# A change to a kernel

A Trainium2 kernel in raw Bass. Each change is traced through the code before it is run; then its result is given, and at the end why.

## The inputs

From the reference program:

~~~python
D_MODEL = 1024
BATCH = 1
SEQ = 256
DEPTH = 2
GRID_W = 64
N_MIXERS = 2
NA_HEADS = 16
NA_HEAD_DIM = D_MODEL // NA_HEADS
NA_KH = 8
NA_KW = 16
DA_HEADS = 8
DA_HEAD_DIM = D_MODEL // (2 * DA_HEADS)
Q_BLOCK = 128
T5_BUCKETS = 32
T5_MAX_DIST = 128
D_FF = 2816
CONV_WIDTH = 3
PLE_DIM = 256
N_NORMS = 5
N_A_LAYERS = (DEPTH + 1) // 2
N_B_LAYERS = DEPTH // 2
EPS = 1e-6
DEPTH_2 = 1
HG_HEADS = 4
HG_KDIM = 128
HG_VDIM = 128
HG_FDIM = HG_HEADS * HG_KDIM
HG_WIDTH = HG_HEADS * HG_VDIM
CHUNK = 64
MLA_HEADS = 4
Q_LORA = 256
KV_LORA = 128
NOPE_DIM = 128
ROPE_DIM = 64
V_DIM = 128
QK_DIM = NOPE_DIM + ROPE_DIM
MLA_WIDTH = MLA_HEADS * V_DIM
QBLOCK = 128
ROPE_THETA = 10000.0
MIX_WIDTH = HG_WIDTH + MLA_WIDTH
IN_SIZES = (HG_FDIM, HG_FDIM, HG_WIDTH, HG_WIDTH, Q_LORA, KV_LORA, ROPE_DIM)
IN_WIDTH = sum(IN_SIZES)
_drawn_inputs = setup_inputs
def setup_inputs(seed=0):
    out = dict(first_inputs(seed))
    for name, value in second_inputs(seed + 1).items():
        if name != "x":
            out[name + "_2"] = value
    return out
def setup_inputs(seed=0):
    import zlib
    import numpy as np
    out = dict(_drawn_inputs(seed))
    spreads = {}
    factors = {'ffn_conv_b': 3.507,
     'ln_ffn1_2': 8.0,
     'ln_mix_2': 6.291,
     'hg_out_norm_2': 26.36,
     'q_a_norm_2': 8.0,
     'kv_a_norm_2': 24.4,
     'ln_ffn2_2': 27.742,
     'ln_ple_2': 64.0,
     'ln_final_2': 8.238,
     'p_2': 3.441,
     'w_ple_gate_2': 5.162,
     'w_ple_proj_2': 3.444}
    for name, (base, spread) in spreads.items():
        noise = np.random.default_rng([zlib.crc32(name.encode()), seed]).standard_normal(out[name].shape)
        drawn = base * np.exp(spread * noise) if base else spread * noise
        out[name] = __import__('jax').numpy.asarray(drawn.astype(out[name].dtype))
    for name, factor in factors.items():
        out[name] = (out[name] * factor).astype(out[name].dtype)
    return out
~~~

## The kernel

This version passes the check below. Parts that the changes do not touch are left out, as marked.

~~~python
from contextlib import ExitStack
import math
import numpy as np
import concourse.bass as bass
from concourse import mybir
ALU = mybir.AluOpType
ACT = mybir.ActivationFunctionType
F32 = mybir.dt.float32
F32R = mybir.dt.float32r
I32 = mybir.dt.int32
AX = mybir.AxisListType
P = 128
S = 256
T = S // P
D = 1024
KT = D // P
BANK = 512
F = 2816
FT = F // P
# ... lines 20 to 23 left out
SLAB = 2048
RAW = 3
RING = 5
WORK = 4
# ... lines 28 to 46 left out
COLUMN_SLABS = {0: [0, 1, 4, 5, 8, 9, 10, 11], 3: [2, 3, 4, 5, 8, 9, 10, 11]}
# ... lines 48 to 52 left out
def plan(w):
    slabs = []
    G = {}
    H = {}
    B = {}
# ... lines 58 to 60 left out
    E = {}
    cols = [0, 0]
    X = {}
    ACC = {}
    def stage(name, groups, steps=()):
        G[name] = count["g"]
# ... lines 67 to 75 left out
    def add(src, k, n, key):
# ... lines 77 to 105 left out
        X[name] = count["x"]
    for t in range(T):
        event(f"pre0.{t}", 1, None, 2, 2)
    for ph, kind in enumerate(PHASES):
# ... lines 110 to 115 left out
        B[ph] = len(slabs)
        if kind in ("na", "da"):
# ... lines 118 to 147 left out
        elif kind in ("ffn", "glu"):
# ... lines 149 to 225 left out
        if kind in ("na", "da"):
# ... lines 227 to 234 left out
def two_blocks(nc, w, out):
    slabs, G, H, B, EV, E, X, ACC, FREE, n_cols = plan(w)
    n_slabs = len(slabs)
    ctx = ExitStack()
    with ctx:
# ... lines 240 to 243 left out
        acc = ctx.enter_context(nc.psum_tensor("acc", [P, 4, BANK], F32))
        work = ctx.enter_context(nc.psum_tensor("work", [P, WORK, BANK], F32))
        raw = sb("raw", [P, RAW, SLAB])
        w_hi = sb("w_hi", [P, RING, SLAB], F32R)
        w_lo = sb("w_lo", [P, RING, SLAB], F32R)
# ... lines 249 to 251 left out
        hT_both = sb("hT_both", [P, KT, 2, S], F32R)
        hT_hi, hT_lo = hT_both[:, :, 0, :], hT_both[:, :, 1, :]
# ... lines 254 to 285 left out
        qT, kT, vtok = z(0, 2048, (KT, S)), z(2048, 4096, (KT, S)), z(4096, 6144, (T, D))
# ... lines 287 to 289 left out
        cbuf, glu, hid32 = z(0, 512, (2, S)), z(512, 1024, (2, S)), z(1024, 1536, (2, S))
# ... lines 291 to 313 left out
        hi_done, lo_done = sem("hi_done"), sem("lo_done")
# ... lines 315 to 317 left out
        bank_free = [sem(f"bank_free{i}") for i in range(WORK)]
# ... lines 319 to 346 left out
        sems = {"used": used, "down": down_done, "acc": acc_full, "gate": gate_full}
        def full(eng, g):
            eng.wait_ge(bank_full[g % WORK], g // WORK + 1)
        def evacuated(eng, g):
# ... lines 351 to 353 left out
            else:
                eng.wait_ge(bank_free[g % WORK], n)
        def open_bank(pe, g):
            if g >= WORK:
                evacuated(pe, g - WORK)
            return work[:, g % WORK, :]
# ... lines 360 to 369 left out
        def ple_next(ph):
            return PHASES[ph + 1] == "ple"
# ... lines 372 to 379 left out
        def backwards(ap):
            step, n = ap.ap[-1]
# ... lines 382 to 384 left out
        def bank(g, a=None):
            v = work[:, g % WORK, :]
            return v if a is None else v.rearrange("p (a b) -> p a b", a=a)
# ... lines 388 to 430 left out
        def _(sp):
# ... lines 432 to 434 left out
            for n, (src, k, c, _) in enumerate(slabs):
                if n == RAW:
                    tap_rows(sp)
                if n >= RAW:
                    sp.wait_ge(lo_done, n - RAW + 1)
# ... lines 440 to 447 left out
        def _(pool):
# ... lines 449 to 497 left out
            pool.wait_ge(hi_done, 2)
# ... lines 499 to 578 left out
        def _(act):
            fed = [0]
            def feed(upto):
                while fed[0] < min(upto, n_slabs):
                    n = fed[0]
                    act.wait_ge(landed[n % RAW], 16 * (n // RAW + 1))
                    if n >= RING:
                        released(act, n - RING)
                    size = slabs[n][1] * slabs[n][2]
                    act.activation(w_hi[:, n % RING, 0:size], raw[:, n % RAW, 0:size], ACT.Copy).then_inc(hi_done, 1)
                    fed[0] += 1
            def square_sum(junk, v, col, scale=1.0):
                act.activation(junk, v, ACT.Square, scale=scale, accum_out=ssq[:, col:col + 1]).then_inc(sq_done, 1)
            def split(dst, src, scale=1.0):
                act.activation(dst, src, ACT.Copy, scale=scale).then_inc(part_hi, 1)
            def tile_parts(ph, t, steps=range(8)):
                if ph < 10:
                    for i in steps:
                        if i >= 2:
                            act.wait_ge(part_ready, H[f"n{ph}.{t}"] - 8 + i - 1)
                        elif (ph, t) in ACC_TURN:
                            act.wait_ge(turn_full, 2 * ACC_TURN.index((ph, t)) + i + 1)
                        else:
                            full(act, G[f"n{ph}.{t}"] + i)
                        k = split_order(ph)[i]
                        split(hT_hi[:, k, t * P:(t + 1) * P], turned_block(ph, t, i), gains_of(ph, k))
            def pre(ph, t, qs=None):
                quarters = ph and PHASES[ph - 1] == "ple" and t == 1
                for q in range(3 if quarters else 2) if qs is None else qs:
                    if q == 1 and quarters:
                        act.wait_ge(x_quarter, ple_index(ph - 1) + 1)
                    elif ph:
                        act.wait_ge(x_ready, 4 * (ph - 1) + 2 * t + min(q, 1) + 1)
                    elif q == 0:
                        act.wait_ge(x_loaded[t], 16)
                    cs = slice(256 + q * 256, 512 + q * 256) if q and quarters else slice(q * 512, (q + 1) * 512)
                    square_sum((pp if ph == 10 else xn)[:, t, cs], x[:, t, cs], E[f"pre{ph}.{t}"][1] + q, 1.0 / 32)
            def post(ph, t, qs=range(2)):
                for q in qs:
                    if ph in ACC:
                        act.wait_ge(acc_full, ACC[ph] + 2 * t + q + 1)
                    else:
                        act.wait_ge(down_done, B[f"down{ph}"] + FT - 1 + 2 * t + q)
# ... lines 622 to 627 left out
            def gates(ph, n):
# ... lines 629 to 631 left out
                dst, src = gate_piece(n)
                act.activation(dst, src, ACT.Sigmoid, scale=rstd[:, c:c + 1]).then_inc(sig_done, 1)
# ... lines 634 to 653 left out
            def gated_end(ph):
# ... lines 655 to 657 left out
                b = B[ph] + 1
                gates(ph, 1)
                pre(ph + 1, 0)
# ... lines 661 to 664 left out
                pre(ph + 1, 1, (0,))
# ... lines 666 to 668 left out
                pre(ph + 1, 1, (1, 2))
# ... lines 670 to 672 left out
            def gated_end_unscaled(ph):
                b = B[ph] + 1
# ... lines 675 to 677 left out
                tile_parts(ph + 1, 0, range(6))
                gates(ph, 3)
# ... lines 680 to 688 stand in the diff
                feed(b + 7)
                tile_parts(8, 0)
                pre(8, 0)
                pre(8, 1)
                tile_parts(8, 1)
            def evac(g, dst, src, func=ACT.Copy):
                full(act, g)
                act.activation(dst, src, func).then_inc(bank_free[g % WORK], 1)
# ... lines 697 to 704 left out
            def weights_turned(ph, u):
                if ph == 0:
                    if 0 < u < 7:
                        full(act, G[f"V0.{u - 1}"])
                    for j in range(2):
                        dst = pts[:, j, :] if u < 7 else sc[:, j, :]
                        evac(G[f"T0.{u}"] + j, dst, bank(G[f"T0.{u}"] + j))
# ... lines 712 to 716 left out
            def head_squares(ph, u):
# ... lines 718 to 724 left out
                act.activation(bass.AP(o.tensor, o.offset, [o.ap[0], [-D, 2], [1, P]]), bank(g)[:, 0:S]
                               .rearrange("p (a b) -> p a b", a=2), ACT.Copy).then_inc(bank_free[g % WORK], 1)
            def output_parts(ph, q):
                hi = aux_hi if q == 0 else hT_hi
                for j in range(2):
                    for t in range(T):
                        src, ks, tile = output_half(ph, q, t, j)
                        if j == 0:
                            full(act, G[f"o{ph}.{q}"] + t)
# ... lines 734 to 736 left out
            def columns_out(ph, n):
                g, f = G[f"c{ph}.{n}"], n // 4 * 2 + n % 2
                if n // 2 % 2 == 0:
                    evac(g, backwards(qT[:, f, :].rearrange("p (t c) -> p t c", t=T)),
                         bank(g)[:, 0:S].rearrange("p (t c) -> p t c", t=T))
                else:
                    evac(g, kT[:, f, :], bank(g)[:, 0:S])
            def values_out(ph, half, t):
                g = G[f"v{ph}.{half}.{t}"]
# ... lines 746 to 753 stand in the diff
                unit_exps(0, 1)
                weights_turned(0, 0)
# ... lines 756 to 769 stand in the diff
                weights_turned(0, 2)
# ... lines 771 to 792 stand in the diff
                unit_exps(0, 7)
                weights_turned(0, 6)
# ... lines 795 to 798 left out
            def attention3():
                b = B[3]
# ... lines 801 to 820 stand in the diff
                unit_exps(3, 2)
                head_squares(3, 1)
                unit_exps(3, 3)
                values_out(3, 1, 0)
                weights_turned(3, 2)
                feed(b + 10)
# ... lines 827 to 849 stand in the diff
                unit_exps(3, 6)
                unit_exps(3, 7)
# ... lines 852 to 861 left out
            def weights_turned7(u):
                if u >= 2:
                    full(act, G[f"V7.{u - 2}"])
                g = G[f"T7.{u}"]
                evac(g, pts7[:, u % 2, :].rearrange("p (a b) -> p a b", a=4), bank(g, 4))
            def ffn(ph, kind):
                b, c0, d0 = B[ph], B[f"tiles{ph}"], B[f"down{ph}"]
                feed(b + 3)
                for c in range(FT):
                    j, g = c // 2, up_bank(ph, c)
                    if c == EARLY_UP and ple_next(ph):
                        full(act, G[f"pT{ph + 1}"])
# ... lines 874 to 876 left out
                    if c % 2 == 0:
                        feed(b + 3 * j + (3 if c or kind == "glu" else 4))
                    elif c < FT - 1:
                        feed(b + 3 * j + 5)
                    act.wait_ge(conv_done, c0 + c + 1)
                    if kind == "ffn":
                        act.activation(glu[:, c % 2, :], cbuf[:, c % 2, :], ACT.Gelu_apprx_tanh).then_inc(act_done, 1)
# ... lines 884 to 890 stand in the diff
                        act.wait_ge(down_done, d0 + c - 1)
                    act.wait_ge(hid_done, c0 + c + 1)
# ... lines 893 to 895 left out
                    elif c == FT - 1:
# ... lines 897 to 901 left out
                if ple_next(ph):
# ... lines 903 to 922 left out
            def gains(src, n):
                act.dma_start(gb[:, 0:n], bass.AP(src.tensor, src.offset, [[0, P], [1, n]])).then_inc(gb_loaded, 16)
            def mixer(b):
# ... lines 926 to 932 left out
                def forget(t):
# ... lines 934 to 936 left out
                    act.activation(kin[:, t, :], bank(g), ACT.Sigmoid, scale=-1.0).then_inc(bank_free[g % WORK], 1)
# ... lines 938 to 1033 left out
            act.dma_start(z(11864, 12120), bass.AP(w["da_lambda"].tensor, 0, [[0, P], [1, 256]])).then_inc(lam_loaded, 16)
# ... lines 1035 to 1074 left out
        def _(dve):
# ... lines 1076 to 1080 left out
            def feed(upto):
                while fed[0] < min(upto, n_slabs):
                    n = fed[0]
                    dve.wait_ge(hi_done, n + 1)
                    size = slabs[n][1] * slabs[n][2]
                    dve.tensor_tensor(w_lo[:, n % RING, 0:size], raw[:, n % RAW, 0:size],
                                      w_hi[:, n % RING, 0:size].bitcast(F32), ALU.subtract).then_inc(lo_done, 1)
                    fed[0] += 1
            def feed_half(i):
                n = fed[0]
                half = slices(slabs[n][1] * slabs[n][2] // 2)[i]
                dve.wait_ge(hi_done, n + 1)
                ins = dve.tensor_tensor(w_lo[:, n % RING, half], raw[:, n % RAW, half],
                                        w_hi[:, n % RING, half].bitcast(F32), ALU.subtract)
                if i == 1:
                    ins.then_inc(lo_done, 1)
# ... lines 1097 to 1107 left out
            def tile_parts(ph, t, steps=range(8)):
                if ph < 10:
                    for i in steps:
                        k, tile = split_order(ph)[i], slice(t * P, (t + 1) * P)
                        split(hT_lo[:, k, tile], turned_block(ph, t, i), hT_hi[:, k, tile],
                              H[f"n{ph}.{t}"] - 8 + i + 1, gains_of(ph, k))
            def normed(ph, t):
                if f"n{ph}.{t}" in X:
                    i, c = E[f"pre{ph}.{t}"]
                    dve.wait_ge(rstd_done, i + 1)
                    for q in range(2):
                        half = slice(q * 512, (q + 1) * 512)
                        dve.tensor_scalar(xn[:, t, half], x[:, t, half], rstd[:, c:c + 1], None, ALU.mult)\
                            .then_inc(xn_ready, 1)
# ... lines 1122 to 1138 left out
            def post_added(ph, t):
                i, c = E[f"post{ph}.{t}"]
                dve.wait_ge(rstd_done, i + 1)
                for q in range(2):
                    half = slice(q * 512, (q + 1) * 512)
                    dve.scalar_tensor_tensor(out=x[:, t, half], in0=xn[:, t, half], scalar=rstd[:, c:c + 1],
                                             in1=x[:, t, half], op0=ALU.mult, op1=ALU.add).then_inc(x_ready, 1)
# ... lines 1146 to 1148 left out
            def add_gated(ph, n):
# ... lines 1150 to 1152 left out
                dve.tensor_tensor(x[:, t, c], x[:, t, c], xn[:, t, c], ALU.add)\
                    .then_inc(x_quarter if n == 3 else x_ready, 1)
            def add(t, q):
                dve.wait_ge(acc_full, ACC[7] + 2 * t + q + 1)
                xv = x[:, t, q * 512:(q + 1) * 512]
                dve.tensor_tensor(xv, acc[:, 2 * t + q, :], xv, ALU.add).then_inc(x_ready, 1)
            def attention_end(ph):
                b = B[f"wo{ph}"]
# ... lines 1161 to 1165 left out
                tile_parts(ph + 1, 0, range(4))
                post_scaled(ph, 1, (1,))
# ... lines 1168 to 1176 stand in the diff
                dve.wait_ge(gb_loaded, 16 * 6)
                for q in range(2):
# ... lines 1179 to 1187 left out
            def gated_end_unscaled(ph):
                b = B[ph] + 1
# ... lines 1190 to 1236 left out
            def expand(u):
                dve.wait_ge(rpb_loaded, 32 if u < 4 else 64)
                if u == 0:
                    dve.wait_ge(wmask_ready, 1)
                src = rpb[:, 2 * (u % 4) * 219:]
                dst = bias[:, 2 * (u % 2):2 * (u % 2) + 2, :]
                dve.tensor_tensor(dst.rearrange("p h (s c) -> p h s c", s=6),
                                  bass.AP(src.tensor, src.offset, [src.ap[0], [219, 2], [RPB_W, 6], [1, 64]]),
                                  bass.AP(wmask[:, :].tensor, wmask[:, :].offset,
                                          [wmask[:, :].ap[0], [0, 2], [0, 6], [1, 64]]), ALU.add).then_inc(table_ready, 1)
            def scores(ph, u):
# ... lines 1248 to 1260 left out
                dve.tensor_reduce(stat[:, u % 4, 0:4], sc[:, slot:slot + 2, :].rearrange("p s (a b) -> p (s a) b", a=2),
                                  AX.X, ALU.max, negate=True).then_inc(max_done, 1)
# ... lines 1263 to 1273 left out
            def output(u):
# ... lines 1275 to 1277 left out
                full(dve, g)
                o, v, r = xn[:, 1, u * P:(u + 1) * P], bank(g), rinv[:, u % 4, :]
                dve.tensor_tensor(bass.AP(o.tensor, o.offset, [o.ap[0], [-D, 2], [64, 2], [1, 64]]),
                                  bass.AP(v.tensor, v.offset, [v.ap[0], [64, 2], [P, 2], [1, 64]]),
                                  bass.AP(r.tensor, r.offset, [r.ap[0], [1, 2], [2, 2], [0, 64]]), ALU.mult)\
                    .then_inc(bank_free[g % WORK], 1)
# ... lines 1284 to 1293 left out
            def output_parts(ph, q):
                hi, lo = (aux_hi, aux_lo) if q == 0 else (hT_hi, hT_lo)
                for j in range(2):
                    for t in range(T):
# ... lines 1298 to 1306 stand in the diff
                taps_out()
                feed(b + 4)
                scores(0, 1)
                expand(2)
                feed(b + 5)
# ... lines 1312 to 1319 stand in the diff
                expand(4)
                scores(0, 3)
# ... lines 1322 to 1336 stand in the diff
                output(4)
                scores(0, 7)
                feed(b + 16)
# ... lines 1340 to 1342 left out
                output(7)
                output_parts(0, 1)
                feed(b + 19)
# ... lines 1346 to 1355 stand in the diff
                scores(3, 3)
                weights(3, 2)
# ... lines 1358 to 1371 stand in the diff
                scores(3, 7)
                weights(3, 6)
# ... lines 1374 to 1378 left out
            def scores7(u):
                u0 = units_before[7]
                dve.wait_ge(s_full, u0 + u + 1)
                dve.scalar_tensor_tensor(out=sc7[:, u, :].rearrange("p (a b) -> p a b", a=2),
                                         in0=acc[:, u, :].rearrange("p (a b) -> p a b", a=2), scalar=QK ** -0.5,
                                         in1=window2(causal[:, :]), op0=ALU.mult, op1=ALU.add).then_inc(s_free, 1)
                dve.wait_ge(s_free, u0 + u + 1)
                dve.tensor_reduce(stat[:, u % 4, 0:2], sc7[:, u, :].rearrange("p (a b) -> p a b", a=2),
                                  AX.X, ALU.max, negate=True).then_inc(max_done, 1)
            def output7(u):
# ... lines 1389 to 1391 left out
                full(dve, g)
# ... lines 1393 to 1396 left out
                ins.then_inc(bank_free[g % WORK], 1)
# ... lines 1398 to 1410 left out
            def ffn(ph, kind):
# ... lines 1412 to 1417 left out
                for c in range(FT):
# ... lines 1419 to 1423 left out
                    dve.tensor_reduce(src, bank(g).rearrange("p (e s) -> p s e", e=2), AX.X, ALU.add)\
                        .then_inc(bank_free[g % WORK], 1)
# ... lines 1426 to 1431 left out
                    else:
                        link(scaled)
                        dst = cbuf[:, c % 2, :]
# ... lines 1435 to 1438 left out
                        dve.scalar_tensor_tensor(out=dst[:, 0:S - 1], in0=src[:, 1:S], scalar=tap[2],
                                                 in1=dst[:, 0:S - 1], op0=ALU.mult, op1=ALU.add).then_inc(conv_done, 1)
# ... lines 1441 to 1448 left out
                    dve.tensor_reduce(hid, bank(g + 1).rearrange("p (e s) -> p s e", e=2), AX.X, ALU.add)\
                        .then_inc(bank_free[(g + 1) % WORK], 1)
                    evacuated(dve, g + 1)
                    dve.wait_ge(act_done, c0 + c + 1)
                    dve.tensor_tensor(hid, glu[:, c % 2, :], hid, ALU.mult).then_inc(hid_done, 1)
# ... lines 1454 to 1457 left out
                    if c == FT - 1:
                        feed(b + 3 * j + (6 if ple_next(ph) else 5))
                    if kind == "glu" and c == 2:
                        for t in range(T):
                            i, r = E[f"pre{ph}.{t}"]
# ... lines 1463 to 1468 left out
                if ple_next(ph):
                    feed(nb + 2)
                def added(t):
                    for q in range(2):
                        dve.wait_ge(down_done, d0 + FT - 1 + 2 * t + q)
                        xv = x[:, t, q * 512:(q + 1) * 512]
                        dve.scalar_tensor_tensor(out=xv, in0=acc[:, 2 * t + q, :], scalar=half_r[:, t:t + 1], in1=xv,
                                                 op0=ALU.mult, op1=ALU.add).then_inc(x_ready, 1)
                if kind == "ffn":
                    post(ph, 0)
                    post_scaled(ph, 1)
                    tile_parts(ph + 1, 0, range(4))
                    post_added(ph, 1)
                    tile_parts(ph + 1, 0, range(4, 8))
                else:
                    added(0)
                    added(1)
                    normed(ph + 1, 0)
                    tile_parts(ph + 1, 0)
                    normed(ph + 1, 1)
                if ple_next(ph):
                    feed(nb + 5)
                    tile_parts(ph + 1, 1)
            def mixer(b):
                def latents(t):
# ... lines 1494 to 1497 left out
                    dve.tensor_scalar(cn[:, t, QLORA:384], bank(g)[:, QLORA:384], rstd[:, c:c + 1], None, ALU.mult)\
                        .then_inc(bank_free[g % WORK], 1)
                def forget(t):
                    dve.wait_ge(f_sig, t + 1)
                    link(dve.tensor_tensor(lg[:, t, :], lg[:, t, :], lbr[:, 1, :], ALU.mult))
                    link(dve.tensor_tensor(lg[:, t, :], lg[:, t, :], lbr[:, 0, :], ALU.add))
# ... lines 1504 to 1530 left out
                def gather(i):
                    for q in range(2):
# ... lines 1533 to 1537 left out
                        dve.copy_predicated(A[:, 4 * q:4 * q + 4, :], bass.AP(m.tensor, m.offset, [m.ap[0], [0, 4], [1, P]]),
                                            bank(g, 4)).then_inc(bank_free[g % WORK], 1)
# ... lines 1540 to 1598 left out
                def gated(t):
# ... lines 1600 to 1602 left out
                    dve.tensor_tensor(v.rearrange("p (h c) -> p h c", h=4), bank(g, 4),
                                      over(rstd[:, c:c + 4], P), ALU.mult).then_inc(bank_free[g % WORK], 1)
# ... lines 1605 to 1615 left out
            dve.tensor_copy(vecT[:, 0:N_EARLY], bank(g)[:, 0:N_EARLY]).then_inc(bank_free[g % WORK], 1)
            normed(0, 1)
            evacuated(dve, g)
            def lambdas():
                dve.wait_ge(lam_loaded, 16)
                link(dve.tensor_tensor(lamp, lamr[:, :, 0, :], lamr[:, :, 1, :], ALU.mult))
                dve.tensor_reduce(lamc[:, 0:2], lamp, AX.X, ALU.add).then_inc(lam_sum, 1)
# ... lines 1623 to 1649 left out
            def taps_out():
# ... lines 1651 to 1656 left out
                dve.tensor_copy(vecT[:, N_EARLY:N_VEC], bank(g)[:, 2 * N_CONV:2 * N_CONV + N_VEC - N_EARLY])\
                    .then_inc(bank_free[g % WORK], 1)
# ... lines 1659 to 1681 left out
        def _(pe):
            def product3(dst, stationary, moving, first, last):
                pe.matmul(dst, stationary[0], moving[0], start=first, stop=False)
                pe.matmul(dst, stationary[0], moving[1], start=False, stop=False)
                return pe.matmul(dst, stationary[1], moving[0], start=False, stop=last)
            def slab(n):
                pe.wait_ge(lo_done, n + 1)
                k, c = slabs[n][1:3]
                return [r[:, n % RING, 0:k * c].rearrange("p (k n) -> p k n", k=k) for r in (w_hi, w_lo)]
            def both(pair, *at):
                return [v[at] for v in pair]
            hT, aux = (hT_hi, hT_lo), (aux_hi, aux_lo)
            every = slice(None)
            def cols(i, n=P):
                return slice(i * n, (i + 1) * n)
# ... lines 1697 to 1709 left out
            def turn_x(ph, t):
                if ph == 10:
                    return
                if PHASES[ph] == "ple":
                    b = [open_bank(pe, G[f"n{ph}.{t}"] + i) for i in range(2)]
                    for k in range(KT):
                        if k % 4 == 0:
                            pe.wait_ge(x_ready, 4 * (ph - 1) + 2 * t + k // 4 + 1)
                        ins = pe.transpose(b[k % 2][:, cols(k // 2)], x[:, t, cols(k)], ident[:, :])
                        if k >= KT - 2:
                            ins.then_inc(bank_full[(G[f"n{ph}.{t}"] + k % 2) % WORK], 1)
                    return
                for q in range(2):
                    if ph in UNSCALED:
                        whole = PHASES[ph - 1] == "ple" and t == 1
                        if whole:
                            pe.wait_ge(x_quarter, ple_index(ph - 1) + 1)
                        pe.wait_ge(x_ready, 4 * (ph - 1) + 2 * t + (2 if whole else q + 1))
                        src = x
                    else:
                        pe.wait_ge(xn_ready, X[f"n{ph}.{t}"] - 1 + q)
                        src = xn
                    b = acc[:, 2 * t + q, :]
                    for i in range(4):
                        ins = pe.transpose(b[:, cols(i)], src[:, t, cols(4 * q + i)], ident[:, :])
                    ins.then_inc(turn_full, 1)
            def turn_scales(ph):
                for t in range(T):
                    i, c = E[f"pre{ph}.{t}"]
                    pe.wait_ge(rstd_done, i + 1)
                    ins = pe.transpose(acc[:, 0, cols(t)], over(rstd[:, c], P), ident[:, :])
                ins.then_inc(scales_full, 1)
# ... lines 1742 to 1785 left out
            def gate_pieces(ph, n):
                for t in range(T):
                    for i in range(4 if t == 0 else 2):
                        half, kh = i // 2, i % 2
                        v = slab(n + i)
                        for k in range(4):
                            if half == 0:
                                split_done(pe, ph, t, 4 * kh + k)
                            ins = product3(acc[:, 2 * t + half, :], both(hT, every, 4 * kh + k, cols(t)),
                                           both(v, every, k, every), kh == 0 and k == 0, kh == 1 and k == 3)
# ... lines 1796 to 1799 left out
                        if t == 0 and i == 0:
                            turn_x(ph, 1)
                if ph + 1 in UNSCALED:
                    turn_x(ph + 1, 0)
                for j in range(2):
                    if j == 1:
                        if ph + 1 not in UNSCALED:
                            turn_x(ph + 1, 0)
                        pe.wait_ge(sig_done, 5 * ple_index(ph) + 3)
                    for kh in range(2):
                        v = slab(n + 2 + kh)
                        for k in range(4):
                            ins = product3(acc[:, 3 - j, 0:256], both(hT, every, 4 * kh + k, cols(1)),
                                           both(v, every, k, cols(j, 256)), kh == 0 and k == 0, kh == 1 and k == 3)
                        if kh == 1:
                            ins.then_inc(acc_full, 1)
# ... lines 1816 to 1826 stand in the diff
                pe.wait_ge(hi_done, 1)
                for c in range(2):
                    b = open_bank(pe, G[f"c0.{c}"])
                    for k in BLOCKS:
                        if c == 0:
                            split_done(pe, 0, 1, k)
                        for part in (hT_hi, hT_lo):
                            pe.matmul(b[:, 0:S], v[:, k, cols(c)], part[:, k, :], start=k == 0 and part is hT_hi, stop=False)
                v = slab(0)[1]
                for c in range(2):
                    g = G[f"c0.{c}"]
                    for k in range(KT):
                        ins = pe.matmul(work[:, g % WORK, 0:S], v[:, k, cols(c)], hT_hi[:, k, :],
                                        start=False, stop=k == KT - 1)
                    ins.then_inc(bank_full[g % WORK], 1)
            def unit_scores(ph, u):
# ... lines 1843 to 1846 left out
                for a in range(2):
                    for j in range(2):
                        p = slice(j * 64, j * 64 + 64)
                        ins = pe.matmul(acc[:, score_bank(u) + j, cols(a, S)], qT[p, u, cols(1 - a)], kT[p, u, :],
# ... lines 1851 to 1874 left out
            def output_turn(ph, q):
                if ph == 0:
                    evacuated(pe, G[f"V0.{4 * q + 3}"])
                for t in range(T):
                    if ph == 3:
                        pe.wait_ge(xn_ready, X[f"o3.{q}.{t}"])
# ... lines 1881 to 1958 left out
            def attention3():
# ... lines 1960 to 2019 left out
                turn_x(4, 0)
                output_piece(3, 1, 1, 1, range(2, 4))
            def ffn(ph):
                b0, c0 = B[ph], B[f"tiles{ph}"]
                def first_tile(ks):
                    for i in range(2):
                        pe.wait_ge(hi_done, b0 + i + 1)
                    for k in ks:
                        split_done(pe, ph, 0, k)
                        for c in range(2):
                            for i in range(2):
                                v = w_hi[:, (b0 + i) % RING, :].rearrange("p (k n) -> p k n", k=KT)
                                g = up_bank(ph, c) + i
                                b = open_bank(pe, g) if k == 0 else work[:, g % WORK, :]
                                pe.matmul(b.rearrange("p (e s) -> p e s", e=2)[:, :, cols(0)], v[:, k, cols(c)],
                                          hT_both[:, k, :, cols(0)], start=k == 0, stop=False)
                def second_tile(c):
# ... lines 2037 to 2043 stand in the diff
                            last = k == (BLOCKS[-1] if c == 0 else KT - 1)
                            pe.matmul(d[i].rearrange("p (e s) -> p e s", e=2)[:, :, cols(1)], v[i][0][:, k, cols(c)],
                                      hT_both[:, k, :, cols(1)], start=False, stop=False)
                            ins = pe.matmul(d[i][:, 0:S], v[i][1][:, k, cols(c)], hT_hi[:, k, :],
# ... lines 2048 to 2053 stand in the diff
                        v, b = slab(n + i), open_bank(pe, g + i)
                        for k in range(KT):
                            pe.matmul(b.rearrange("p (e s) -> p e s", e=2), v[0][:, k, cols(c % 2)], hT_both[:, k, :, :],
                                      start=k == 0, stop=False)
                        for k in range(KT):
# ... lines 2059 to 2069 stand in the diff
                                ins.then_inc(down_done, 1)
                n = 6 if PHASES[ph - 1] in ("na", "da") else 4
                first_tile(BLOCKS[:n])
                turn_x(ph, 1)
                first_tile(BLOCKS[n:])
                second_tile(0)
                for c in range(1, FT):
                    if c == EARLY_UP and ple_next(ph):
                        pe.wait_ge(prow_loaded, 16 * (ph // 3 + 1))
                        turn(G[f"pT{ph + 1}"], [prow[:, t, cols(k)] for k in range(2) for t in range(T)])
                    if c == 1:
                        second_tile(c)
# ... lines 2082 to 2089 stand in the diff
                    for i in range(4):
                        if i == 3:
                            turn_x(ph + 1, 0)
                        g = pp_bank(ph + 1, i)
                        b = open_bank(pe, g)
                        for k in range(2):
# ... lines 2096 to 2103 stand in the diff
                    d = open_bank(pe, g) if kh == 0 else work[:, g % WORK, :]
                    for k in range(4):
                        split_done(pe, 7, t, 4 * kh + k)
                        ins = product3(d[:, 0:width], both(hT, every, 4 * kh + k, cols(t)), both(v, every, k, every),
# ... lines 2108 to 2118 left out
                def gate_piece(t, kh):
                    v = slab(b + 10 + kh)
                    if kh == 0:
                        pe.wait_ge(s_free, units_before[7] + t + 1)
                    for k in range(4):
                        ins = product3(acc[:, t, :], both(hT, every, 4 * kh + k, cols(t)), both(v, every, k, every),
# ... lines 2125 to 2129 left out
                def scores(u):
                    p = slice(64 * (u % 2), 64 * (u % 2) + 64)
                    for a in range(2):
                        dst = acc[:, u, cols(a, S)]
# ... lines 2134 to 2204 left out
                for t in range(T):
                    g = G["vm"] + t
                    d = open_bank(pe, g).rearrange("p (h c) -> p h c", h=MLA_HEADS)
                    product3(d, both(aux, every, 2, cols(t)), vv, True, True).then_inc(bank_full[g % WORK], 1)
# ... lines 2209 to 2286 left out
                pe.wait_ge(xn_ready, X["hg.0"])
                turn(G["om"], [xn[:, 0, cols(i)] for i in range(4)])
                late_piece(1, 1)
                pe.wait_ge(xn_ready, X["hg.1"])
# ... lines 2291 to 2336 left out
~~~

## The check

Each version is built for the chip and then run in the instruction-level simulator with its race detector on. The run must end, and the outputs must be finite and agree with the reference within bounds. A version can fail by a data race, a semaphore race, a deadlock, NaN or inf, wrong values, a read of memory that it has not written, or a refusal by the build. The simulator fills memory that was never written with NaN and refuses most reads of bytes that still belong to an earlier tile.

## Change 1, to the kernel above

~~~diff
--- before.py
+++ after.py
@@ -680,9 +680,10 @@
                 tile_parts(ph + 1, 0, range(6, 8))
                 pre(ph + 1, 0)
                 gates(ph, 4)
+                pre(ph + 1, 1, (0, 1))
                 feed(b + 7)
                 tile_parts(ph + 1, 1)
-                pre(ph + 1, 1)
+                pre(ph + 1, 1, (2,))
                 table(ACT.Silu)
             def mixer_end():
                 b = B["wo7"]
@@ -746,8 +747,6 @@
                 evac(g, vtok[:, t, half * 512:(half + 1) * 512], bank(g))
             def attention0():
                 b = B[0]
-                columns_out(0, 2)
-                columns_out(0, 3)
                 feed(b + 4)
                 unit_exps(0, 0)
                 feed(b + 5)
@@ -756,14 +755,10 @@
                 values_out(0, 0, 0)
                 values_out(0, 0, 1)
                 feed(b + 7)
-                columns_out(0, 4)
                 weights_turned(0, 1)
                 feed(b + 8)
-                columns_out(0, 5)
                 feed(b + 9)
-                columns_out(0, 6)
                 feed(b + 10)
-                columns_out(0, 7)
                 unit_exps(0, 2)
                 unit_exps(0, 3)
                 values_out(0, 1, 0)
@@ -771,22 +766,14 @@
                 values_out(0, 1, 1)
                 weights_turned(0, 3)
                 feed(b + 11)
-                columns_out(0, 8)
                 feed(b + 12)
-                columns_out(0, 9)
                 feed(b + 13)
-                columns_out(0, 10)
                 output_parts(0, 0)
-                columns_out(0, 11)
                 feed(b + 14)
-                columns_out(0, 12)
                 unit_exps(0, 4)
                 unit_exps(0, 5)
-                columns_out(0, 13)
-                columns_out(0, 14)
                 weights_turned(0, 4)
                 feed(b + 15)
-                columns_out(0, 15)
                 feed(b + 16)
                 weights_turned(0, 5)
                 unit_exps(0, 6)
@@ -801,20 +788,12 @@
                 values_out(3, 0, 0)
                 feed(b + 5)
                 values_out(3, 0, 1)
-                columns_out(3, 0)
-                columns_out(3, 1)
                 feed(b + 6)
-                columns_out(3, 2)
-                columns_out(3, 3)
                 feed(b + 7)
                 unit_exps(3, 0)
-                columns_out(3, 4)
                 unit_exps(3, 1)
-                columns_out(3, 5)
-                columns_out(3, 6)
                 weights_turned(3, 0)
                 feed(b + 8)
-                columns_out(3, 7)
                 head_squares(3, 0)
                 weights_turned(3, 1)
                 feed(b + 9)
@@ -827,23 +806,15 @@
                 values_out(3, 1, 1)
                 weights_turned(3, 3)
                 head_squares(3, 2)
-                columns_out(3, 8)
                 head_squares(3, 3)
                 feed(b + 11)
-                columns_out(3, 9)
                 feed(b + 12)
-                columns_out(3, 10)
                 output_parts(3, 0)
-                columns_out(3, 11)
                 feed(b + 14)
-                columns_out(3, 12)
                 unit_exps(3, 4)
                 unit_exps(3, 5)
-                columns_out(3, 13)
-                columns_out(3, 14)
                 weights_turned(3, 4)
                 feed(b + 15)
-                columns_out(3, 15)
                 head_squares(3, 4)
                 weights_turned(3, 5)
                 head_squares(3, 5)
@@ -884,7 +855,7 @@
                     else:
                         act.activation(glu[:, c % 2, :], gsum[:, c % 2, :], ACT.Silu).then_inc(act_done, 1)
                     if c % 2 == 0:
-                        feed(b + 3 * j + 4)
+                        feed(b + 3 * j + (4 if c or kind == "glu" else 5))
                     elif c == FT - 1:
                         feed(b + 3 * j + 5)
                     if c >= 2:
@@ -1168,9 +1139,9 @@
                 tile_parts(ph + 1, 0, range(4, 6))
                 post_added(ph, 1)
                 tile_parts(ph + 1, 0, range(6, 8))
+                tile_parts(ph + 1, 1)
                 if ph == 3:
                     feed_half(1)
-                tile_parts(ph + 1, 1)
             def first_rows_out():
                 i, c = E["pre10.0"]
                 dve.wait_ge(rstd_done, i + 1)
@@ -1298,9 +1269,22 @@
                         src, ks, tile = output_half(ph, q, t, j)
                         split(lo[:, ks, tile], src, hi[:, ks, tile], H[f"o{ph}.{q}"] - 3 + 2 * j + t,
                               subg[:, 0:1] if ph == 3 else None)
+            def column(ph, n):
+                g, f = G[f"c{ph}.{n}"], n // 4 * 2 + n % 2
+                full(dve, g)
+                if n // 2 % 2 == 0:
+                    v = bank(g).rearrange("p (e t c) -> p t c e", e=2, t=T)
+                    step, size = v.ap[2]
+                    src = bass.AP(v.tensor, v.offset + step * (size - 1), [v.ap[0], v.ap[1], [-step, size], v.ap[3]])
+                    dst = qT[:, f, :].rearrange("p (t c) -> p t c", t=T)
+                else:
+                    src, dst = bank(g).rearrange("p (e s) -> p s e", e=2), kT[:, f, :]
+                dve.tensor_reduce(dst, src, AX.X, ALU.add).then_inc(bank_free[g % WORK], 1)
             def attention0():
                 b = B[0]
                 feed(b + 3)
+                column(0, 2)
+                column(0, 3)
                 expand(0)
                 scores(0, 0)
                 expand(1)
@@ -1312,8 +1296,12 @@
                 expand(3)
                 feed(b + 6)
                 feed(b + 7)
+                column(0, 4)
                 output(0)
+                column(0, 5)
                 output(1)
+                column(0, 6)
+                column(0, 7)
                 feed(b + 8)
                 feed(b + 9)
                 scores(0, 2)
@@ -1322,15 +1310,23 @@
                 feed(b + 10)
                 expand(5)
                 output(2)
+                column(0, 8)
                 output(3)
+                column(0, 9)
                 feed(b + 11)
+                column(0, 10)
                 feed(b + 12)
                 output_parts(0, 0)
+                column(0, 11)
                 scores(0, 4)
                 expand(6)
+                column(0, 12)
                 scores(0, 5)
+                column(0, 13)
+                expand(7)
+                column(0, 14)
                 feed(b + 13)
-                expand(7)
+                column(0, 15)
                 feed(b + 14)
                 feed(b + 15)
                 scores(0, 6)
@@ -1346,10 +1342,16 @@
             def attention3():
                 b = B[3]
                 feed(b + 6)
+                for n in range(4):
+                    column(3, n)
                 scores(3, 0)
+                column(3, 4)
                 scores(3, 1)
+                column(3, 5)
                 weights(3, 0)
+                column(3, 6)
                 feed(b + 7)
+                column(3, 7)
                 weights(3, 1)
                 feed(b + 8)
                 scores(3, 2)
@@ -1358,14 +1360,22 @@
                 feed(b + 9)
                 weights(3, 3)
                 feed(b + 10)
+                column(3, 8)
                 scaled_outputs(3, 0)
+                column(3, 9)
                 feed(b + 11)
+                column(3, 10)
                 output_parts(3, 0)
+                column(3, 11)
                 scores(3, 4)
+                column(3, 12)
                 feed(b + 12)
                 scores(3, 5)
+                column(3, 13)
                 weights(3, 4)
+                column(3, 14)
                 feed(b + 13)
+                column(3, 15)
                 weights(3, 5)
                 feed(b + 14)
                 scores(3, 6)
@@ -1816,11 +1826,15 @@
                         elif j == 1:
                             ins.then_inc(used, 1)
             def half_columns(ph, n):
-                v, g = slab(B[ph] + COLUMN_SLABS[ph][n // 2]), G[f"c{ph}.{n}"]
-                b = open_bank(pe, g)
+                s, g = B[ph] + COLUMN_SLABS[ph][n // 2], G[f"c{ph}.{n}"]
+                v, b = [w[:, s % RING, :].rearrange("p (k n) -> p k n", k=KT) for w in (w_hi, w_lo)], open_bank(pe, g)
+                pe.wait_ge(hi_done, s + 1)
                 for k in range(KT):
-                    ins = product3(b[:, 0:S], both(v, every, k, cols(n % 2)), both(hT, every, k, every),
-                                   k == 0, k == KT - 1)
+                    pe.matmul(b.rearrange("p (e s) -> p e s", e=2), v[0][:, k, cols(n % 2)], hT_both[:, k, :, :],
+                              start=k == 0, stop=False)
+                pe.wait_ge(lo_done, s + 1)
+                for k in range(KT):
+                    ins = pe.matmul(b[:, 0:S], v[1][:, k, cols(n % 2)], hT_hi[:, k, :], start=False, stop=k == KT - 1)
                 ins.then_inc(bank_full[g % WORK], 1)
             def first_columns():
                 v = w_hi[:, 0, :].rearrange("p (k n) -> p k n", k=KT)
@@ -2037,7 +2051,7 @@
                     v = [slab(b0 + i) for i in range(2)]
                     d = [work[:, (up_bank(ph, c) + i) % WORK, :] for i in range(2)]
                     for n, (k, i) in enumerate(FIRST_UP if c == 0 else [(k, i) for i in range(2) for k in range(KT)]):
-                            if c == 0 and n == 12:
+                            if c == 0 and n == 12 and ph != 6:
                                 turn_scales(ph)
                             if c == 0 and i == 0:
                                 split_done(pe, ph, 1, k)
@@ -2048,6 +2062,8 @@
                                             start=False, stop=last)
                             if last:
                                 ins.then_inc(bank_full[(up_bank(ph, c) + i) % WORK], 1)
+                    if c == 0 and ph == 6:
+                        turn_scales(ph)
                 def up(c):
                     g, n = up_bank(ph, c), b0 + 3 * (c // 2) - (c >= 2)
                     for i in range(2):
@@ -2059,11 +2075,13 @@
                             ins = pe.matmul(b[:, 0:S], v[1][:, k, cols(c % 2)], hT_hi[:, k, :],
                                             start=False, stop=k == KT - 1)
                         ins.then_inc(bank_full[(g + i) % WORK], 1)
-                def down(c):
+                def down(c, ts=range(T)):
                     v = slab(b0 + min(3 * (c // 2) + 4, 3 * STEPS - 1))
                     pe.wait_ge(hid_ready, c0 + c + 1)
-                    for t in range(T):
+                    for t in ts:
                         for half in range(2):
+                            if (c, t, half) == (FT - 1, 1, 1) and not ple_next(ph):
+                                turn_x(ph + 1, 0)
                             ins = product3(acc[:, 2 * t + half, :], both(aux, every, c % 2, cols(t)),
                                            both(v, every, c % 2, cols(half, 512)), c == 0, c == FT - 1)
                             if c == FT - 1 or (c < FT - 2 and t == 1 and half == 1):
@@ -2082,8 +2100,9 @@
                     else:
                         up(c)
                         down(c - 2)
-                down(FT - 2)
-                down(FT - 1)
+                for t in range(T):
+                    down(FT - 2, [t])
+                    down(FT - 1, [t])
                 if ple_next(ph):
                     pe.wait_ge(part_ready, H[f"pT{ph + 1}"])
                     v = slab(B[ph + 1])
@@ -2096,8 +2115,6 @@
                             ins = product3(b, both(aux, every, 2 + k, cols(i // 2)), both(v, every, k, cols(i % 2, 512)),
                                            k == 0, k == 1)
                         ins.then_inc(bank_full[g % WORK], 1)
-                else:
-                    turn_x(ph + 1, 0)
             def mixer(b):
                 def tile_rows(g, n, width, t, kh):
                     v = slab(n + kh)
~~~

### Trace

**Step 1. Hunks in order.**
- ACT `gated_end_unscaled`: `pre(ph + 1, 1, (0, 1))` moves ahead of `feed(b+7)` and `tile_parts`; `(2,)` stays behind. Touches ssq, xn junk, sq_done.
- ACT `attention0` / `attention3`: `columns_out` calls removed (0: n=2..15; 3: n=0..15).
- ACT `ffn`: at c=0, kind "ffn", the feed rises from b+4 to b+5.
- DVE `attention_end`: `tile_parts(ph+1,1)` now precedes `feed_half(1)`.
- DVE: new `column` (tensor_reduce from a work bank to qT/kT, bank_free), with calls spread over attention0/3.
- PE `half_columns`: waits hi_done, then 512-column matmuls, then lo_done and the low part.
- PE `second_tile`: `turn_scales` for ph 6 moves to the end.
- PE `down`: gains `ts`; the last two c are interleaved by tile; `turn_x(ph+1,0)` moves inside, before the last product.

**Step 2. Is `pre(…, 1, (0, 1))` safe early?** q=0 waits x_ready 4(ph-1)+3. q=1 waits x_quarter, posted by `add_gated` n=3, the instruction that has just read xn 512:768. The junk slice for q=1 is 256+256=512 to 768, so it overwrites only consumed bytes. sq_done order is unchanged, since only feed and parts were crossed. Whether DVE feeds slab b+6 before that add is in left-out lines, so that one wait cannot be settled.

**Step 3. Does `column` produce the right layout?** PE writes `b` as (e s): e=0 holds hi·hi, e=1 hi·lo, and w_lo·hT_hi is added to `b[:, 0:S]`. The width is 2·256 = 512 fp32, one bank. `start` is only at k=0, covering the whole bank. For q columns, v is p t c e with steps 128, 1, 256; `src` begins at +127 with step -1 over c, which equals writing backwards as `backwards(qT…)` did. The output is [P,2,128], the reduction covers e=2. For k columns, 256 sums go to kT. There is one PSUM input on VectorE and the output is fp32 SBUF: legal.

**Step 4. Columns c0.0 and c0.1?** `first_columns` still fills only 0:S, and the removed ACT calls begin at n=2. `columns_out` reads `[:, 0:S]`, which matches; their calls stand in left-out lines.

**Step 5. Are the slabs for `column` fed in time?** Phase 0: c2,c3 use slab 1 (feed 3 done); c4,c5 slab 4 and c6,c7 slab 5 (feed 7 done); c8,c9 slab 8 (feed 9 done); c10,c11 slab 9 (feed 10); c12,c13 slab 10 (feed 11); c14,c15 slab 11 (feed 12). Phase 3: c0..c5 use slabs 2,3,4, c6,c7 slab 5 (feed 6), then 8..11 with feeds 9..12 done. The raw ring: ACT's slab 15 in phase 0 needs lo_done 13, and DVE's feed(b+13) comes before c15, whose bank needs only slab 11. No cycle appears in printed lines. PE's order of units is left out.

**Step 6. Can `half_columns` read w_hi or w_lo too soon?** w_hi follows `pe.wait_ge(hi_done, s + 1)`, w_lo follows `lo_done, s + 1`. ACT rewrites a ring slot only after `released(act, n - RING)`. Closed by those waits.

**Step 7. ACT feed(b+5) at c=0.** Slab b+4 needs its raw load, which waits lo_done ≥ b+2. conv_done for c=0 already required PE's `slab(b0)` and `slab(b0+1)`, hence lo_done b+2. Its ring slot belonged to slab b-1 of the prior phase. No stall.

**Step 8. `feed_half(1)` after tile_parts(4,1).** Those parts need `turn_x(4,1)`, which PE reaches after `first_tile(BLOCKS[:6])`, waiting only hi_done b0+1, b0+2. The raw load of slab b0+1 needs lo_done b0-1. The half-fed slab cannot be a wo slab, since `post_scaled(3,1)` already consumed the finished output. `slab(b0)` with lo_done first appears in `second_tile`. The order holds.

**Step 9. `turn_scales(6)`.** It writes acc bank 0 with transposes; the matmuls crossed write work banks. It comes before down(0), whose `start` reopens acc. Its rstd needs ACT's last `pre(6,1,(2,))`, which waits on nothing later in PE. Harmless.

**Step 10. Counts in `down`.** FT=22. c=0..19 give 20 increments of down_done, c=20 none, c=21 four. Interleaved order: c20 t0, c21 t0 (21, 22), c20 t1, c21 t1 (23, 24). Consumers wait `d0 + FT - 1 + 2 * t + q` = d0+21..24. Both c use slab b0+min(34,32)=b0+32. Each bank still receives c=20 before c=21. Counts agree.

**Step 11. Can `turn_x(ph + 1, 0)` be met before the product for (21, 1, 1)?** When PE arrives, down_done stands at d0+23; acc bank 3 has not had its last product. The condition `not ple_next(ph)` selects ph 6: phase 7 is the mixer (`B["wo7"]`, `ACC[7]`), while the ffn phases 1 and 4 and the glu phase 8 lead to ple phases.

What does `turn_x(7, 0)` wait for? If 7 is not in UNSCALED: `pe.wait_ge(xn_ready, X[f"n{ph}.{t}"] - 1 + q)`. The membership line is left out, but the printed use decides: the mixer's `forget` takes `ACT.Sigmoid, scale=-1.0` straight from the bank with no rstd, so its input is already normalised; and DVE's glu branch calls `normed(ph + 1, 0)`, the printed writer of that xn and incrementer of xn_ready for it.

**Step 12. Who posts that xn_ready, and when?** DVE's glu branch, untouched by the diff:
`added(0)`, `added(1)`, `normed(ph + 1, 0)`.
`added(0)` passes on d0+21 and d0+22. `added(1)` q=0 passes on d0+23. `added(1)` q=1 waits d0+24. That increment belongs to the product for (21, 1, 1), which PE issues only after `turn_x(7, 0)`. `turn_x` waits for xn_ready from `normed(7, 0)`, which DVE issues only after `added(1)`. PE waits on DVE and DVE waits on PE: a closed cycle, independent of timing.

**Step 13. Does anything break the cycle?** No other printed instruction posts the n7.0 increments, and a blocked wait stops later work on its own queue: the Trainium skill's PSUM page calls VectorE's queue strict FIFO and has matmuls start in program order. In the old code `turn_x(ph+1,0)` stood after all four products, so d0+24 came first. Only a scalar x_ready wait (7 in UNSCALED) would escape, and step 11 speaks against it.

**Step 14. Weighing.** The columns, slab waits, counts and layout hold in printed lines; the early `pre` has one unseen neighbour. The certain fault is in phase 6's tail: PE at `turn_x(7, 0)` and DVE at `added(1)`, q=1, should wait for each other for ever. The forecast is a deadlock.

Verdict before the run: it deadlocks (chance of passing: 6 in 100).

### Result

The version deadlocked.

~~~text
DeadlockException: Deadlock detected!
simulate(): machine quiescent with 59 timeline(s) still parked — deadlock:
  core 0 I-11203: parked on SemWait { wait: SyncWait { sync_type: semaphore, id: 143, ant_name: Some("xn_ready"), wait_mode: sem_ge_imm, wait_value: Some(13), wait_reg: None }, receive_overhead_ns: 29 }
  core 0 I-2305: parked on SemWait { wait: SyncWait { sync_type: semaphore, id: 144, ant_name: Some("x_ready"), wait_mode: sem_ge_imm, wait_value: Some(28), wait_reg: None }, receive_overhead_ns: 8 }
[cut]
~~~

## Trying a fix

Step 12 found it. The `xn_ready` wait for 13 fits PE in `turn_x(7, 0)`; `x_ready` 28 = 4·6+2+1+1 fits `pre(7, 1)`, short of the last `added(1)` post. The message is cut. `normed(7, 0)` must precede `added(1)`, which keeps the early turn.

~~~diff
--- before.py
+++ after.py
@@ -1493,6 +1493,6 @@
                 else:
                     added(0)
+                    normed(ph + 1, 0)
                     added(1)
-                    normed(ph + 1, 0)
                     tile_parts(ph + 1, 0)
                     normed(ph + 1, 1)
~~~

`normed(7, 0)` then needs only `rstd_done` for tile 0, hence `x_ready` 26 and `down_done` d0+22, both before PE's turn. Banks 0 and 1 are already read by `added(0)`, and the semaphore totals stay the same. The likely ACT wait in `pre(7, 1)` suggests `pre(7, 0)` had run. Left-out pool lines remain a risk, as does an early `pre` fault in `gated_end_unscaled`. Chance of passing: 80 in 100.

The patched version passed the check.

The pass confirms that the cycle is gone with the early `turn_x` kept, and that neither feared fault shows in this check; the patched version was not run on a chip. It is a cure. It adds one order: `added(1)` now stands behind the `rstd_done` wait for tile 0. The forecast's pool and ACT risks rested on left-out lines. No run tested the change's other hunks alone.

## Why change 1 failed

A wait may not stand in front of an instruction on its own engine whose increment the poster of the awaited semaphore needs before it posts. The rule comes from the code's waits and each engine's program order. Before the change `turn_x(ph + 1, 0)` followed all four last products, so PE issued the product that posts d0+24 before it waited. A chip would hang as well (not run): the Trainium skill's page on debugging hangs lists unsatisfiable semaphore waits as a cause.

The trace in hindsight. Step 12 decided it, by setting d0+24 against the printed order `added(0)`, `added(1)`, `normed(ph + 1, 0)`.

Step 11 inferred from `forget` and the printed `normed` call that phase 7 is not in UNSCALED; the parked xn_ready wait, and the pass once `normed(7, 0)` alone was moved, bear that out. Step 8's "waiting only" is too strong: `first_tile` also calls `split_done(pe, ph, 0, k)` and `open_bank`. Step 11's "glu phase 8" and step 10's slab b0+32 rest on left-out PHASES and STEPS. Steps 2, 4 and 5 also leaned on unseen lines: `add_gated`'s slice, the calls for c0.0 and c0.1, and PE's unit order. The patched version keeps the code they judged, and the check found no fault in it.

To carry over. When a wait moves ahead of an instruction that posts a semaphore, check that the engine posting the awaited semaphore does not first wait, directly or through another engine, for that instruction's increment.
